# A change to a kernel

A Trainium2 kernel in Tile for eight cores. Each change is traced through the code before it is run; then its result is given, and at the end why.

## The inputs

From the reference program:

~~~python
D_MODEL = 1024
BATCH = 1
SEQ = 512
DEPTH = 1
GDN_HEADS = 8
GDN_HEAD_DIM = 128
GDN_WIDTH = GDN_HEADS * GDN_HEAD_DIM
GDN_CONV = 4
GDN_CHUNK = 64
SC_WIDTH = D_MODEL
SC_CONV = 3
N_EXPERTS = 32
TOP_K = 4
D_FF = D_MODEL
SWIGLU_LIMIT = 7.0
SWIGLU_ALPHA = 1.702
MOE_BLOCK = 128
NORM_EPS = 1e-6
IN_SPLITS = (3 * GDN_WIDTH, GDN_WIDTH, GDN_HEADS, GDN_HEADS, SC_WIDTH, SC_WIDTH, SC_WIDTH, D_MODEL, D_MODEL)
D_IN = 4 * GDN_WIDTH + 2 * GDN_HEADS + 3 * SC_WIDTH + 2 * D_MODEL
kernel_name = 'hybrid_gdn_shortconv_moe_block'
_drawn_inputs = setup_float32
def setup_float32(seed: int = 0) -> dict:
    key = jax.random.key(0)
    ks = jax.random.split(key, 20)
    f32 = jnp.float32
    L = DEPTH
    def nrm(k, shape, fan_in):
        return jax.random.normal(k, shape, f32) * (fan_in ** -0.5)
    def gain(k, shape):
        return 1.0 + 0.02 * jax.random.normal(k, shape, f32)
    def small(k, shape):
        return 0.01 * jax.random.normal(k, shape, f32)
    dt = jnp.exp(jax.random.uniform(ks[6], (L, GDN_HEADS), f32, math.log(1e-3), math.log(1e-1)))
    return {
        'x': jax.random.normal(ks[0], (BATCH, SEQ, D_MODEL), f32),
        'norm_mix_g': gain(ks[1], (L, D_MODEL)),
        'w_in': nrm(ks[2], (L, D_MODEL, D_IN), D_MODEL),
        'gdn_conv_w': nrm(ks[3], (L, GDN_CONV, 3 * GDN_WIDTH), GDN_CONV),
        'gdn_A_log': jnp.log(jax.random.uniform(ks[4], (L, GDN_HEADS), f32, 1.0, 16.0)),
        'gdn_dt_bias': dt + jnp.log(-jnp.expm1(-dt)),
        'gdn_norm_g': gain(ks[5], (L, GDN_HEAD_DIM)),
        'w_o_gdn': nrm(ks[7], (L, GDN_WIDTH, D_MODEL), GDN_WIDTH),
        'sconv_w': nrm(ks[8], (L, SC_CONV, SC_WIDTH), SC_CONV),
        'w_o_sconv': nrm(ks[9], (L, SC_WIDTH, D_MODEL), SC_WIDTH),
        'w_mix_out': nrm(ks[10], (L, D_MODEL, D_MODEL), D_MODEL),
        'norm_ffn_g': gain(ks[11], (L, D_MODEL)),
        'w_router': nrm(ks[12], (L, D_MODEL, N_EXPERTS), D_MODEL),
        'b_router': small(ks[13], (L, N_EXPERTS)),
        'w_gate_up': nrm(ks[14], (L, N_EXPERTS, D_MODEL, 2 * D_FF), D_MODEL),
        'b_gate_up': small(ks[15], (L, N_EXPERTS, 2 * D_FF)),
        'w_down': nrm(ks[16], (L, N_EXPERTS, D_FF, D_MODEL), D_FF),
        'b_down': small(ks[17], (L, N_EXPERTS, D_MODEL)),
        'norm_final_g': gain(ks[18], (D_MODEL,)),
    }
def setup_float32(seed=0):
    import zlib
    import numpy as np
    out = dict(_drawn_inputs(seed))
    spreads = {}
    factors = {'b_gate_up': 8.0, 'b_down': 8.0, 'norm_final_g': 2.911}
    for name, (base, spread) in spreads.items():
        noise = np.random.default_rng([zlib.crc32(name.encode()), seed]).standard_normal(out[name].shape)
        drawn = base * np.exp(spread * noise) if base else spread * noise
        out[name] = __import__('jax').numpy.asarray(drawn.astype(out[name].dtype))
    for name, factor in factors.items():
        out[name] = (out[name] * factor).astype(out[name].dtype)
    return out
def setup_inputs():
    return {k: jnp.asarray(v).astype(jnp.bfloat16) for k, v in setup_float32(0).items()}
~~~

## The kernel

This version passes the check below. Parts that the changes do not touch are left out, as marked.

~~~python
from contextlib import ExitStack
import concourse.bass as bass
import concourse.tile as tile
from concourse import mybir
AX = ("core_a", "core_b", "hbm")
F32 = mybir.dt.float32
F16 = mybir.dt.float16
BF = mybir.dt.bfloat16
I32 = mybir.dt.int32
ALU = mybir.AluOpType
ACTF = mybir.ActivationFunctionType
GROUPS = [list(range(8))]
CAP = 96
WIN = 64
N1 = 20
N2 = 8
DEP = mybir.DependencyInfo(mybir.DependencyClass.Sync, mybir.DependencyReason.DATA)
NWARM = 18
NEG = -30000.0
EPS = 1e-6
def input_shard_spec():
    return {
        "gdn_A_log": (None, AX),
        "gdn_dt_bias": (None, AX),
        "sconv_w": (None, None, AX),
        "w_o_gdn": (None, None, AX),
        "w_o_sconv": (None, None, AX),
        "w_gate_up": (None, AX, None, None),
        "b_gate_up": (None, AX, None),
        "w_down": (None, AX, None, None),
    }
def kernel(tc, ins, outs):
    nc = tc.nc
    V, A, P, T, SP = nc.vector, nc.scalar, nc.gpsimd, nc.tensor, nc.sync
    ET = mybir.EngineType
    x_d = ins["x"][0]
    w_in = ins["w_in"][0]
    out = outs[0][0]
    pid = nc.partition_id()
    with ExitStack() as st:
# ... lines 41 to 48 left out
        ps = st.enter_context(tc.psum_pool(name="ps", bufs=8))
        def bank(shape, dtype=F32, name="pb"):
            return ps.tile(shape, dtype, tag="bank", name=name)
        sco = per.tile([128, 2, 8, 512], F16, name="sco")
        scall, oall = sco[:, 0], sco[:, 1]
        mrgT = per.tile([128, 8, 64], F16, name="mrgT")
        xpk = per.tile([64, 2, 512], F16, name="xpk")
        wpk = per.tile([64, 32], F16, name="wpk")
        xall = [per.tile([128, 4, 512], F16, name=f"xall{n}") for n in range(2)]
        wall = per.tile([128, 4, 32], F16, name="wall")
        pall = sco[:, 0].bitcast(BF)
        fall = sco[:, 1].bitcast(BF)
        coll = st.enter_context(tc.collective(
            replica_groups=GROUPS, sems=10,
            shared_outs=[sco[:], mrgT[:], xall[0][:], xall[1][:], wall[:]]))
        st.enter_context(tc.manual_schedule(engines={ET.PE, ET.Activation, ET.DVE, ET.SP}))
        def xchg(i, dst, src, **kw):
            inc = coll.remote_dma_broadcast_einops(dst, src, remote_sem=coll.sems[i], **kw)
            coll.wait_inc(coll.sems[i], inc, acquire=[dst])
        rows = cst.tile([32, 128], BF, name="rows")
        rows2 = cst.tile([64, 128], BF, name="rows2")
        warm = tmp.tile([128, 512], BF, name="warm", bufs=1)
# ... lines 71 to 73 left out
        for t in range(4):
            xt = mx.tile([128, 1024], BF, name=f"xin{t}", tag="xr", bufs=4)
            SP.dma_start(out=xt[:], in_=x_d[t * 128:(t + 1) * 128, :])
            xin.append(xt)
        dums = cst.tile([128, 1], F32, name="dums")
        V.memset(dums[:], 0.0)
        dumo = cst.tile([128, 1], F32, name="dumo")
        A.activation(dumo[:], dums[:], ACTF.Softplus)
        al = cst.tile([128, 2], BF, name="al")
        rowg = cst.tile([8, 128], BF, name="rowg")
        SP.dma_start(out=rowg[:], in_=ins["norm_mix_g"][0].rearrange("(k p) -> k p", p=128))
        offs = dict(q=0, k=1024, v=2048, z=3072, xs=4112, gb=5136, gc=6160, gA=7184, gB=8208)
        wb = {}
        def load_w(n):
            wb[n] = wp.tile([128, 8, 128], BF, name=f"w_{n}", tag="wblk", bufs=11)
            SP.dma_start(out=wb[n][:], in_=w_in[:, bass.ds(pid * 128 + offs[n], 128)].rearrange("(k p) c -> p k c", p=128))
        load_w("k")
        wab = wp.tile([128, 8, 2, 8], BF, name="wab")
        SP.dma_start(out=wab[:], in_=w_in[:, 4096:4112].rearrange("(k p) (s c) -> p k s c", p=128, s=2))
        SP.dma_start(out=rows[8:20], in_=ins["gdn_conv_w"][0].rearrange("j (b c) -> (j b) c", c=1024)[:, bass.ds(pid * 128, 128)])
        SP.dma_start(out=al[:, 0:1], in_=ins["gdn_A_log"][0:1, 0:1].to_broadcast([128, 1]))
        SP.dma_start(out=al[:, 1:2], in_=ins["gdn_dt_bias"][0:1, 0:1].to_broadcast([128, 1]))
        load_w("v")
        SP.dma_start(out=rows[20:23], in_=ins["sconv_w"][0])
        SP.dma_start(out=rows[23:24], in_=ins["gdn_norm_g"][0:1])
        SP.dma_start(out=rows[24:32], in_=ins["norm_ffn_g"][0].rearrange("(k p) -> k p", p=128))
        for n in ["q", "xs", "gc", "gb", "z", "gA", "gB"]:
            load_w(n)
        SP.dma_start(out=rows2[:], in_=ins["b_gate_up"][0].rearrange("e (m c) -> (e m) c", c=128))
        xown = per.tile([64, 1024], BF, name="xown")
        SP.dma_start(out=xown[:], in_=x_d[bass.ds(pid * 64, 64), :])
        wr = per.tile([128, 8, 32], BF, name="wr")
        SP.dma_start(out=wr[:], in_=ins["w_router"][0].rearrange("(k p) c -> p k c", p=128))
        brt = per.tile([64, 32], BF, name="brt")
        SP.dma_start(out=brt[:], in_=ins["b_router"][0:1].to_broadcast([64, 32]))
        wog = wp.tile([128, 8, 128], BF, name="wog")
        wos = wp.tile([128, 8, 128], BF, name="wos")
        SP.dma_start(out=wos[:], in_=ins["w_o_sconv"][0].rearrange("(k p) c -> p k c", p=128))
        SP.dma_start(out=wog[:], in_=ins["w_o_gdn"][0].rearrange("(k p) c -> p k c", p=128))
        g3 = per.tile([128, 512], BF, name="g3")
        bdn = per.tile([64, 512], BF, name="bdn")
        chunks, cdma = {}, []
        order = [(0, j) for j in range(8)]
        for e in range(4):
            order += [(e + 1, j) for j in range(8) if e < 3] + [(e, 8 + j) for j in range(4)]
        def load_chunk(pool, i, on=None):
            e, j = order[i]
            if j < 8:
                c = pool.tile([128, 2048], BF, name=f"wgu{e}_{j}", tag="wch")
                d = SP.dma_start(out=c[:], in_=ins["w_gate_up"][0, e, j * 128:(j + 1) * 128, :])
            else:
                c = pool.tile([128, 2, 1024], BF, name=f"wdn{e}_{j}", tag="wch")
                d = SP.dma_start(out=c[:], in_=ins["w_down"][0, e].rearrange("(k p) c -> p k c", p=128)[:, 2 * (j - 8):2 * (j - 8) + 2, :])
            chunks[(e, j)] = c
            cdma.append(d)
            gate(d, cdma[-4] if len(cdma) > 3 else None)
            gate(d, on)
        nload = [0]
        def load(n, on=None):
            for _ in range(n):
                i = nload[0]
                nload[0] += 1
                load_chunk(wch1 if i < N1 or (i - N1) % (N1 + N2) >= N2 else wch2[0], i, on)
        def gate(d, on):
            if on is not None:
                tc.add_manual_dep(d.ins, on.ins.name, DEP)
        def diag(dtype, name, n=128, val=1.0):
            t = cst.tile([n, n], dtype, name=name)
            P.memset(t[:], 0.0)
            P.affine_select(out=t[:], in_=t[:], compare_op=ALU.not_equal, fill=val, base=0,
                            pattern=[[-1, n]], channel_multiplier=1)
            return t
        idf = diag(F32, "idf")
        triu = cst.tile([128, 128], F32, name="triu")
        P.memset(triu[:], 1.0)
        P.affine_select(out=triu[:], in_=triu[:], compare_op=ALU.is_ge, fill=0.0, base=0,
                        pattern=[[1, 128]], channel_multiplier=-1)
        ioh = cst.tile([128, 2, WIN], F16, name="ioh")
        P.iota(ioh[:, 0], pattern=[[1, WIN]], base=1, channel_multiplier=0, allow_small_or_imprecise_dtypes=True)
        P.iota(ioh[:, 1], pattern=[[-1, WIN]], base=WIN, channel_multiplier=0, allow_small_or_imprecise_dtypes=True)
        pwc = cst.tile([128, 4, 4], F32, name="pwc")
        for i, v in enumerate([-0.5, -1.0, 0.5, 2.718281828459045]):
            V.memset(pwc[:, i], v)
        onesf = cst.tile([128, 128], F32, name="onesf")
        V.memset(onesf[:], 1.0)
        onesh = cst.tile([128, 128], BF, name="onesh")
        V.memset(onesh[:], 1.0)
        idh = cst.tile([128, 128], F16, name="idh")
        V.tensor_copy(idh[:], idf[:])
        idb = cst.tile([128, 128], BF, name="idb")
        V.tensor_copy(idb[:], idf[:])
        tris = cst.tile([128, 128], BF, name="tris")
        V.tensor_sub(tris[:], triu[:], idf[:])
        id4 = mx.tile([128, 4, 128], F16, name="id4")
        mT4 = mx.tile([128, 4, 128], BF, name="mT4", tag="c5")
        blk4 = mx.tile([128, 4, 128], F16, name="blk4", tag="c7")
        off4 = mx.tile([128, 4, 128], F16, name="off4", tag="c8")
# ... lines 171 to 174 left out
        V.tensor_scalar(mT4[:, 0], triu[:], -1.0, -NEG, op0=ALU.add, op1=ALU.mult)
        for t_, s_ in ((id4, idh[:]), (mT4, mT4[:, 0]), (blk4, blk4[:, 0]), (off4, off4[:, 0])):
            for c in range(0 if t_ is id4 else 1, 4):
                P.tensor_copy(t_[:, c], s_)
        wu_p = bank([128, 512], name="wu_p")
        for i in range(NWARM):
            T.matmul(wu_p[:], lhsT=warm[:, 0:128], rhs=warm[:], start=True, stop=True)
        g_p = bank([128, 8], BF, name="g_p")
        T.transpose(g_p[:], rowg[:], idb[:8, :8])
        gcol = cst.tile([128, 8], F32, name="gcol")
        colv = cst.tile([128, 32], F32, name="colv")
        rT_p = []
        def load_colv_pe():
            rT_p.append(bank([128, 32], BF, name="rT_p"))
            T.transpose(rT_p[0][:], rows[:], idb[:32, :32])
        dgs = {}
        def build_dg(eng, n, taps, col0, step):
            t = mx.tile([128, 4, 128], F16, name=f"dg_{n}", tag=dict(k="c2", v="c3", q="c4", s="c13")[n])
            for j in range(taps):
                eng.tensor_scalar(t[:, j], idh[:], colv[:, col0 + step * j:col0 + step * j + 1], None, op0=ALU.mult)
            dgs[n] = t
        def powr(dst, src, which):
            n = src.shape[1]
            P.tensor_tensor(dst, src, pwc[:src.shape[0], which, 0:n], op=ALU.pow)
        ssx = cst.tile([128, 4], F32, name="ssx")
        ssx2 = cst.tile([128, 1], F32, name="ssx2")
        rx = cst.tile([128, 4], F32, name="rx")
        dgx = mx.tile([128, 4, 128], F16, name="dgx", tag="c1")
        junk = mx.tile([128, 1024], BF, name="junk", tag="jA")
        junk2 = mx.tile([128, 1024], BF, name="junk2", tag="jB")
        xT = mx.tile([128, 8, 512], F16, name="xT")
        pv = V.partition_id()
        wabs = cst.tile([128, 8, 2], BF, name="wabs")
# ... lines 208 to 218 left out
        for t in range(4):
            V.tensor_scalar(dgx[:, t], idh[:], rx[:, t:t + 1], None, op0=ALU.mult)
        V.tensor_copy(wabs[:], wab[:, :, :, bass.ds(pv, 1)].rearrange("p k s o -> p k (s o)"))
        def warmup(n):
            wu = bank([128, 512], name="wu_p")
            for _ in range(n):
                T.matmul(wu[:], lhsT=warm[:, 0:128], rhs=warm[:], start=True, stop=True)
        for j in range(2):
            for kb in range(4):
                pt = bank([128, 2, 256], name="xT_p")
                for ki in range(2):
                    k = 2 * kb + ki
                    for ti in range(2):
                        T.matmul(pt[:, ki, ti * 128:(ti + 1) * 128], lhsT=xin[2 * j + ti][:, k * 128:(k + 1) * 128], rhs=dgx[:, 2 * j + ti], start=True, stop=True)
                k = 2 * kb
                A.activation(xT[:, k, j * 256:(j + 1) * 256], pt[:, 0], ACTF.Copy, scale=gcol[:, k:k + 1])
                V.tensor_scalar(xT[:, k + 1, j * 256:(j + 1) * 256], pt[:, 1], gcol[:, k + 1:k + 2], None, op0=ALU.mult)
        alf = cst.tile([128, 2], F32, name="alf")
        V.tensor_copy(alf[:], al[:])
        neA = cst.tile([128, 1], F32, name="neA")
        P.tensor_tensor(neA[:], pwc[:, 3, 0:1], alf[:, 0:1], op=ALU.pow)
        V.tensor_scalar(neA[:], neA[:], -1.0, None, op0=ALU.mult)
        def proj(n):
            p = bank([128, 512], name=f"p_{n}")
            for k in range(8):
                T.matmul(p[:], lhsT=wb[n][:, k], rhs=xT[:, k], start=(k == 0), stop=(k == 7))
            return p
        def conv(n, taps, src):
            p = bank([128, 512], name=f"c_{n}")
            for j in range(taps):
                T.matmul(p[:], lhsT=dgs[n][:, j], rhs=src[:, j:j + 512], start=(j == 0), stop=(j == taps - 1))
            return p
        def t4(name, tag=None, bufs=None):
            return mx.tile([128, 4, 128], F16, name=name, tag=tag or name, bufs=bufs)
        def pads(n, w):
            pr = mx.tile([128, 516], F16, name=f"pr_{n}", tag=f"pr_{n}")
            P.memset(pr[:, 0:w], 0.0)
            return pr
        prk, prv, prq, prs = pads("k", 3), pads("v", 3), pads("q", 3), pads("s", 2)
        warmup(6)
        ab_p = bank([128, 4, 2], name="ab_p")
        for c in range(4):
            for k in range(8):
                T.matmul(ab_p[:, c], lhsT=xT[:, k, c * 128:(c + 1) * 128], rhs=wabs[:, k], start=(k == 0), stop=(k == 7))
        spl = cst.tile([128, 4], F32, name="spl")
        A.activation(spl[:], ab_p[:, :, 0], ACTF.Softplus, bias=alf[:, 1:2])
        tb = cst.tile([128, 4], F32, name="tb")
# ... lines 266 to 268 left out
        gg = cst.tile([128, 4], F32, name="gg")
        V.tensor_scalar(gg[:], spl[:], neA[:], None, op0=ALU.mult)
        tgs = mx.tile([128, 4, 128], F32, name="tgs", tag="jB")
# ... lines 272 to 275 left out
        beta = cst.tile([128, 4], F32, name="beta")
        V.tensor_scalar(beta[:], tb[:], 0.5, 0.5, op0=ALU.mult, op1=ALU.add)
        A.activation(prk[:, 3:515], pk[:], ACTF.Copy)
        gc_p = bank([128, 4], name="gc_p")
        T.matmul(gc_p[:], lhsT=triu[:], rhs=gg[:], start=True, stop=True)
        gb_p = bank([128, 4, 128], name="gb_p")
        for c in range(4):
            T.matmul(gb_p[:, c], lhsT=onesf[:], rhs=tgs[:, c], start=True, stop=True)
        ngc = cst.tile([128, 4], F32, name="ngc")
        V.tensor_scalar(ngc[:], gc_p[:], -1.0, None, op0=ALU.mult)
        dT = mx.tile([128, 4, 128], F32, name="dT", tag="jA")
        V.tensor_add(dT[:], gb_p[:], mT4[:])
        ekd = cst.tile([128, 4], F32, name="ekd")
# ... lines 289 to 293 left out
        def silu2(n, cp):
            th = tmp.tile([128, 512], F16, name=f"th_{n}", tag="th", bufs=1)
            A.activation(th[:], cp[:], ACTF.Tanh, scale=0.5)
            s = mx.tile([128, 512], F16, name=f"s_{n}", tag=dict(k="c11", v="c12").get(n, f"s_{n}"))
            V.scalar_tensor_tensor(s[:], in0=th[:], scalar=1.0, in1=cp[:], op0=ALU.add, op1=ALU.mult)
            return s
        DT = t4("DT", "c6")
        egb = mx.tile([128, 4, 128], F16, name="egb")
# ... lines 302 to 307 left out
        sqk = tmp.tile([128, 512], BF, name="sqk", tag="sq", bufs=1)
        V.tensor_mul(sqk[:], kT[:], kT[:])
        ss_p = bank([128, 8], name="ss_p")
        def ssum(i, s):
            for c in range(4):
                T.matmul(ss_p[:, i * 4 + c:i * 4 + c + 1], lhsT=s[:, c * 128:(c + 1) * 128], rhs=onesh[:, 0:1], start=True, stop=True)
# ... lines 314 to 319 left out
        ka = cst.tile([128, 4], F32, name="ka")
        V.tensor_scalar(ka[:], ss_p[:, 0:4], 4 * EPS, None, op0=ALU.add)
        rk2 = cst.tile([128, 4], F32, name="rk2")
        V.reciprocal(rk2[:], ka[:])
        vs = cst.tile([128, 4], F32, name="vs")
        powr(vs[:], ka[:], 2)
        V.tensor_mul(rk2[:], rk2[:], beta[:])
        AT = t4("AT0", "c16")
        for c in range(4):
            V.scalar_tensor_tensor(AT[:, c], in0=kk_p[:, c], scalar=rk2[:, c:c + 1], in1=DTa[:, c], op0=ALU.mult, op1=ALU.mult)
        TT = t4("TT0", "TT", 2)
# ... lines 331 to 334 left out
        PT = t4("PT", "c15")
        V.tensor_mul(PT[:], kk_p[:], DTb[:])
        NT = t4("NT", "c14")
        P.tensor_tensor(NT[:], PT[:], off4[:], op=ALU.mult)
        wmix = []
        def load_wmix(k0, k1):
            for k in range(k0, k1):
                w_ = wp.tile([128, 1024], BF, name=f"wmix{k}", tag="wblk", bufs=11)
                d = SP.dma_start(out=w_[:], in_=ins["w_mix_out"][0][k * 128:(k + 1) * 128, :])
                cdma.append(d)
                gate(d, cdma[-4])
                wmix.append(w_)
# ... lines 347 to 350 left out
        def fill(n=1):
            for _ in range(n):
                if fills:
                    fills.pop(0)()
        fv = {}
        def fproj(n, fin):
            def step(i):
                def f():
                    if i == 0:
                        fv["p_" + n] = bank([128, 512], name=f"p_{n}")
                    for k in (2 * i, 2 * i + 1):
                        T.matmul(fv["p_" + n][:], lhsT=wb[n][:, k], rhs=xT[:, k], start=(k == 0), stop=(k == 7))
                    if i == 3:
                        fin(fv["p_" + n])
                return f
            for i in range(4):
                fills.append(step(i))
        def evac_to(n, func=None, scale=1.0):
            def fin(p):
                t = mx.tile([128, 512], F16, name=f"e_{n}", tag=dict(xs="zs", gb="c10").get(n, f"e_{n}"))
                fv[n + "_i"] = A.activation(t[:], p[:], func or ACTF.Copy, scale=scale)
                fv[n] = t
            return fin
        fproj("xs", evac_to("xs"))
        def fin_gc(p):
            V.tensor_mul(prs[:, 2:514], p[:], fv["xs"][:])
        fproj("gc", fin_gc)
        ghalf = cst.tile([128, 1], F32, name="ghalf")
        V.tensor_scalar(ghalf[:], colv[:, 23:24], 0.5, None, op0=ALU.mult)
        def f_xo():
            xo_p = bank([128, 8, 64], BF, name="xo_p")
            for k in range(8):
                T.transpose(xo_p[:, k], xown[:, k * 128:(k + 1) * 128], idb[:64, :64])
            A.activation(xoT[:], xo_p[:], ACTF.Copy)
        xoT = mx.tile([128, 8, 64], F32, name="xoT", tag="jB")
        fproj("gb", evac_to("gb"))
        build_dg(V, "s", 3, 20, 1)
        def f_conv():
            scp = conv("s", 3, prs)
            sc = mx.tile([128, 512], F16, name="sc", tag="sc")
            d = V.tensor_mul(sc[:], scp[:], fv["gb"][:])
            load(1, d)
            xchg(0, scall, sc[:], repeat="R p f -> S p R f")
        fills.append(f_conv)
        def fin_z(p):
            t = mx.tile([128, 512], F16, name="e_z", tag="c9")
            A.activation(t[:], p[:], ACTF.Tanh, scale=0.5)
            zs = mx.tile([128, 512], F16, name="zs", tag="zs")
            V.scalar_tensor_tensor(zs[:], in0=t[:], scalar=1.0, in1=p[:], op0=ALU.add, op1=ALU.mult)
            fv["zs"] = zs
# ... lines 401 to 404 left out
        def tr4(src, name):
            p = bank([128, 4, 128], F16, name=name)
            for c in range(4):
                T.transpose(p[:, c], src[:, c], idh[:])
            return p
        def mm4(lhs, rhs, name):
            p = bank([128, 4, 128], name=name)
            for c in range(4):
                T.matmul(p[:, c], lhsT=lhs[:, c], rhs=rhs[:, c], start=True, stop=True)
            return p
        def addmm(lhs, rhs, add, name):
            p = bank([128, 4, 128], name=name + "p")
            t = t4(name, name[:2], 2 if name[:2] == "TT" else None)
            for c in range(4):
                T.matmul(p[:, c], lhsT=lhs[:, c], rhs=rhs[:, c], start=True, stop=(c < 2))
                if c >= 2:
                    T.matmul(p[:, c], lhsT=idh[:], rhs=add[:, c], start=False, stop=True)
            V.tensor_add(t[:, 0:2], p[:, 0:2], add[:, 0:2])
            A.activation(t[:, 2:4], p[:, 2:4], ACTF.Copy)
            return t
# ... lines 425 to 433 left out
        egc = cst.tile([128, 4], F32, name="egc")
        egl = cst.tile([128, 4], F32, name="egl")
        for lv in range(4):
# ... lines 437 to 443 left out
            if prev is not None:
                TT = addmm(prev, TT, TT, f"TT{lv}")
# ... lines 446 to 461 left out
            elif lv == 2:
                R0 = mx.tile([128, 4, 2, 128], F16, name="R0", tag="xr", bufs=4)
                aqT = mx.tile([128, 4, 2, 128], F16, name="aqT", tag="xr", bufs=4)
# ... lines 465 to 474 left out
        sqq = tmp.tile([128, 512], BF, name="sqq", tag="sq", bufs=1)
# ... lines 476 to 481 left out
        TT = addmm(prev, TT, TT, "TT4")
        ssum(1, sqq)
        rqe = cst.tile([128, 4], F32, name="rqe")
# ... lines 485 to 490 left out
        M, MT = t4("M", "c15"), t4("MT", "c2")
# ... lines 492 to 494 left out
        def apply(lhs, R, name):
            Rn = mx.tile([128, 4, 2, 128], F16, name=name, tag="xr", bufs=4)
            for hh in range(2):
                p = bank([128, 2, 2, 128], name=f"{name}p{hh}")
                for c in range(2):
                    T.matmul(p[:, c], lhsT=lhs[:, 2 * hh + c], rhs=R[:, 2 * hh + c], start=True, stop=True)
                if hh == 0:
                    V.tensor_copy(Rn[:, 0:2], p[:])
                else:
                    A.activation(Rn[:, 2:4], p[:], ACTF.Copy)
            return Rn
# ... lines 506 to 509 left out
        IMT = t4("IMT", "c3")
# ... lines 511 to 513 left out
        GT = addmm(M2, IMT, IMT, "GT")
        fill(2)
        UW = apply(GT, R1, "UW")
# ... lines 517 to 520 left out
        S = [None]
        def s_evac(c, sp):
            s = mx.tile([128, 128], F16, name=f"S{c + 1}")
            A.activation(s[:], sp[:], ACTF.Copy)
            S.append(s)
# ... lines 526 to 537 left out
        trq = bank([128, 128], name="trq")
        T.matmul(trq[:], lhsT=UW[:, 3, 1], rhs=aqT[:, 3, 1], start=True, stop=True)
        for c in (1, 2):
            V.scalar_tensor_tensor(AcT[:, c], in0=idh[:], scalar=egl[:, c:c + 1], in1=trp[:, c - 1, 0], op0=ALU.mult, op1=ALU.subtract)
        V.tensor_sub(QeT[:, 1:3], qg[:, 1:3], trp[:, :, 1])
        V.tensor_sub(QeT[:, 3], qg[:, 3], trq[:])
        o_p = [bank([128, 2, 128], name=f"o_p{j}") for j in range(2)]
        oraw = t4("oraw", "c7")
        sso = cst.tile([128, 4], F32, name="sso")
        ro = cst.tile([128, 4], F32, name="ro")
        dgo = t4("dgo", "c8")
        oT = mx.tile([128, 512], F16, name="oT", tag="c14")
        def o_mm(c):
            d = o_p[c // 2][:, c % 2]
            T.matmul(d, lhsT=aqT[:, c, 1], rhs=UW[:, c, 0], start=True, stop=(c == 0))
            if c > 0:
                T.matmul(d, lhsT=QeT[:, c], rhs=S[c][:], start=False, stop=True)
        def o_stat(c):
            jo = tmp.tile([128, 128], F32, name="jo", tag="jo")
            d = o_p[c // 2][:, c % 2]
            A.activation(jo[:], d, ACTF.Square, accum_out=sso[:, c:c + 1])
            V.tensor_copy(oraw[:, c], d)
        def o_pow(j):
            s_ = slice(2 * j, 2 * j + 2)
            V.scalar_tensor_tensor(sso[:, s_], in0=sso[:, s_], scalar=1.0 / 128, in1=rqe[:, s_], op0=ALU.mult, op1=ALU.add)
            powr(ro[:, s_], sso[:, s_], 0)
        def o_dg(j):
            for c in (2 * j, 2 * j + 1):
                V.tensor_scalar(dgo[:, c], idh[:], ro[:, c:c + 1], None, op0=ALU.mult)
        def o_out(j):
            oT_p = bank([128, 2, 128], name="oT_p")
            for c in range(2):
                T.matmul(oT_p[:, c], lhsT=oraw[:, 2 * j + c], rhs=dgo[:, 2 * j + c], start=True, stop=True)
            f_ = slice(256 * j, 256 * j + 256)
            d = V.scalar_tensor_tensor(oT[:, f_], in0=oT_p[:].rearrange("p c i -> p (c i)"), scalar=ghalf[:], in1=fv["zs"][:, f_], op0=ALU.mult, op1=ALU.mult)
            xchg(1 + j, oall[:, :, f_], oT[:, f_], repeat="R p f -> S p R f")
            if j == 1:
                load(3, d)
        def s_step(c):
            sp = bank([128, 128], name=f"S_p{c}")
            T.matmul(sp[:], lhsT=aqT[:, c, 0], rhs=UW[:, c, 0], start=True, stop=False)
            T.matmul(sp[:], lhsT=AcT[:, c], rhs=S[c][:], start=False, stop=True)
            s_evac(c, sp)
        o_mm(0)
# ... lines 582 to 601 left out
        wrf = mx.tile([128, 8, 32], F32, name="wrf", tag="xr", bufs=4)
        wrs = mx.tile([128, 8, 2, 32], F16, name="wrs", tag="c9")
# ... lines 604 to 606 left out
        m4 = cst.tile([64, 8], F32, name="m4")
        V.memset(m4[:], 3.0e38)
        def pos8(m):
            return 2 * (m % 4) + m // 4
        g2d = mx.tile([128, 8, 128], F16, name="g2d", tag="jA")
        for k in range(8):
            V.tensor_scalar(g2d[:, k], idh[:], colv[:, 24 + k:25 + k], None, op0=ALU.mult)
        fill(99)
        rT2_p = bank([128, 64], BF, name="rT2_p")
        T.transpose(rT2_p[:], rows2[:], idb[:64, :64])
        bcol = cst.tile([128, 64], F32, name="bcol")
# ... lines 618 to 621 left out
        mB = mx.tile([128, 512], F32, name="mB", tag="xr", bufs=4)
        V.scalar_tensor_tensor(mB[:], in0=fv["gB"][:], scalar=1.0, in1=yb_p[:], op0=ALU.add, op1=ALU.mult)
        mA = mx.tile([128, 512], F32, name="mA", tag="xr", bufs=4)
        mrg = mx.tile([128, 512], F16, name="mrg", tag="c10")
        for j in range(2):
            f_ = slice(256 * j, 256 * j + 256)
            ya_p = bank([128, 256], name="ya_p")
            for k in range(8):
                T.matmul(ya_p[:], lhsT=wog[:, k], rhs=oall[:, k, f_], start=(k == 0), stop=(k == 7))
            V.scalar_tensor_tensor(mA[:, f_], in0=fv["gA"][:, f_], scalar=1.0, in1=ya_p[:], op0=ALU.add, op1=ALU.mult)
            d = V.tensor_add(mrg[:, f_], mA[:, f_], mB[:, f_])
        xchg(3, mrgT[:], mrg[:].rearrange("p (s f) -> p s f", s=8), rearrange="R p S f -> S p R f")
        load(4, d)
# ... lines 635 to 638 left out
        hT = per.tile([128, 4, 2, 64], F32, name="hT")
        hTs = [mx.tile([128, 4, 2, 64], F16, name=f"hTs{i}", tag=f"c{12 + i}") for i in range(2)]
        for dst in (hTs[0], hT):
            for a in range(2):
                V.scalar_tensor_tensor(dst[:, :, a], in0=hp[:, 4 * a:4 * a + 4], scalar=0.5, in1=xoT[:, 4 * a:4 * a + 4], op0=ALU.mult, op1=ALU.add)
        hi, lo = (t[:].rearrange("p k a t -> p (k a) t") for t in hTs)
        sqh = mx.tile([128, 8, 64], F16, name="sqh", tag="c11")
        A.activation(sqh[:], hi, ACTF.Square)
        xps = []
        for n in range(2):
            xp = bank([64, 4, 128], name=f"xp{n}")
            for k in range(4):
                T.matmul(xp[:, k], lhsT=hi[:, pos8(4 * n + k)], rhs=g2d[:, 4 * n + k], start=True, stop=True)
            xps.append(xp)
        ssh_p = bank([64, 1], name="ssh_p")
        for k in range(8):
            T.matmul(ssh_p[:], lhsT=sqh[:, k], rhs=onesh[:, 0:1], start=(k == 0), stop=(k == 7))
        ssh = cst.tile([64, 1], F32, name="ssh")
        V.tensor_scalar(ssh[:], ssh_p[:], 1.0 / 1024, EPS, op0=ALU.mult, op1=ALU.add)
        r2 = cst.tile([64, 1], F32, name="r2")
        powr(r2[:], ssh[:], 0)
        V.tensor_sub(lo, hT[:].rearrange("p k a t -> p (k a) t"), hi)
        lg_p = bank([64, 32], name="lg_p")
        for k in range(8):
            for i in range(2):
                T.matmul(lg_p[:], lhsT=hi[:, pos8(k)], rhs=wrs[:, k, i], start=(k == 0 and i == 0), stop=False)
        for k in range(8):
            T.matmul(lg_p[:], lhsT=lo[:, pos8(k)], rhs=wrs[:, k, 0], start=False, stop=(k == 7))
        lg = cst.tile([64, 32], F32, name="lg")
        V.scalar_tensor_tensor(lg[:], in0=lg_p[:], scalar=r2[:], in1=brt[:], op0=ALU.mult, op1=ALU.add)
        for n in range(2):
            A.activation(xpk[:, n].rearrange("p (k d) -> p k d", k=4), xps[n][:], ACTF.Copy, scale=r2[:])
        xsz = dict(repeat="R (q p) f -> S (R p) q f", sizes=dict(q=4, p=16))
        xchg(4, xall[0][:], xpk[:, 0], **xsz)
        m8 = cst.tile([64, 8], F32, name="m8")
        V.max(m8[:], lg[:])
        nm = cst.tile([64, 1], F32, name="nm")
        V.tensor_scalar(nm[:], m8[:, 0:1], -1.0, None, op0=ALU.mult)
        ex = cst.tile([64, 32], F32, name="ex")
        A.activation(ex[:], lg[:], ACTF.Exp, bias=nm[:])
        V.tensor_copy(m4[:, 0:4], m8[:, 0:4])
        mr = cst.tile([64, 32], F32, name="mr")
        V.match_replace(mr[:], m4[:], lg[:], -3.0e38)
        msk = cst.tile([64, 32], F32, name="msk")
        V.tensor_tensor(msk[:], mr[:], lg[:], op=ALU.not_equal)
        em = cst.tile([64, 32], F32, name="em")
        sm = cst.tile([64, 1], F32, name="sm")
        V.scalar_tensor_tensor(em[:], in0=msk[:], scalar=1.0, in1=ex[:], op0=ALU.mult, op1=ALU.mult, accum_out=sm[:])
        rs = cst.tile([64, 1], F32, name="rs")
        V.reciprocal(rs[:], sm[:])
        V.tensor_scalar(wpk[:], em[:], rs[:], None, op0=ALU.mult)
        wpk2 = cst.tile([64, 64], F16, name="wpk2")
        wT = cst.tile([64, 2, 64], F16, name="wT")
        V.memset(wT[:], 0.0)
        xchg(5, wall[:], wpk[:], **xsz)
        xchg(9, xall[1][:], xpk[:, 1], **xsz)
        for j in range(2):
            V.tensor_copy(wpk2[:, 32 * j:32 * j + 32], wpk[:])
        warmup(9)
        wT_p = bank([64, 64], F16, name="wT_p")
        T.transpose(wT_p[:], wpk2[:], idh[:64, :64])
        A.activation(wT[0:32, 0], wT_p[0:32], ACTF.Copy)
        A.activation(wT[32:64, 1], wT_p[32:64], ACTF.Copy)
        g1.close()
        mx = st.enter_context(tc.sbuf_pool(name="mx2", bufs=1, reuse_waits="tile"))
        wch2.append(st.enter_context(tc.sbuf_pool(name="wch2", bufs=N2, reuse_waits="tile")))
        part = mx.tile([128, 4, 1024], BF, name="part")
        fin = mx.tile([128, 512], BF, name="fin")
        jh = mx.tile([128, 512], BF, name="jh")
        pair = mx.tile([128, 128], F32, name="pair")
        wl = cst.tile([128, 4, 4], F32, name="wl")
        mine = wall[:, :, bass.ds(pv * 4, 4)]
        mk = cst.tile([128, 16], BF, name="mk")
# ... lines 712 to 714 left out
        rk_p = bank([128, 16], name="rk_p")
        T.matmul(rk_p[:], lhsT=tris[:], rhs=mk[:], start=True, stop=False)
        mk4 = mk[:].rearrange("p (h a e) -> p h a e", h=2, a=2)
        T.matmul(rk_p[:].rearrange("p (h a e) -> p h a e", h=2, a=2)[:, :, 1], lhsT=onesh[:], rhs=mk4[:, :, 0], start=False, stop=True)
        ct_p = bank([128, 2, 4], name="ct_p")
        for a in range(2):
            T.matmul(ct_p[:], lhsT=onesh[:], rhs=mk4[:, :, a], start=(a == 0), stop=(a == 1))
        pos = cst.tile([128, 16], F32, name="pos")
        V.scalar_tensor_tensor(pos[:], in0=rk_p[:], scalar=1.0, in1=mk[:], op0=ALU.add, op1=ALU.mult)
        sel = mx.tile([128, 4, 4, WIN], F16, name="sel")
        for q in range(4):
            V.tensor_tensor(sel[:, q], ioh[:, q // 2].unsqueeze(1).to_broadcast([128, 4, WIN]), pos[:, q * 4:q * 4 + 4].unsqueeze(2).to_broadcast([128, 4, WIN]), op=ALU.is_equal)
        xg = mx.tile([128, 8, 4, CAP], F16, name="xg")
        for kg in range(2):
            xp_ = [bank([128, 4, CAP], name="xg_p") for _ in range(4)]
            for q in range(4):
                for w0, w1 in ((0, WIN),) if q < 2 else ((CAP - WIN, WIN), (WIN, CAP)) if q == 2 else ((CAP - WIN, CAP),):
                    if q < 2:
                        rh = sel[:, q]
                    else:
                        rh = sel[:, q, :, w0 - (CAP - WIN):w1 - (CAP - WIN)]
                    for k in range(4):
                        T.matmul(xp_[k][:, :, w0:w1], lhsT=xall[kg][:, q, k * 128:(k + 1) * 128], rhs=rh, start=(q == 0), stop=(q == 3))
            for k in range(4):
                if k % 2 == 0:
                    A.activation(xg[:, 4 * kg + k], xp_[k][:], ACTF.Copy)
                else:
                    V.tensor_copy(xg[:, 4 * kg + k], xp_[k][:])
        cnt = mx.tile([128, 2, 4], F32, name="cnt")
        V.tensor_copy(cnt[:], ct_p[:])
        full = mx.tile([128, 4], F32, name="full")
        hmax = mx.tile([128, 4], F32, name="hmax")
        fulli = mx.tile([128, 4], I32, name="fulli")
        fmax = mx.tile([128, 1], I32, name="fmax")
        wsp = mx.tile([128, 4, 4], F32, name="wsp")
        wmn = mx.tile([128, 4, 4], F32, name="wmn")
# ... lines 751 to 759 left out
        swT = mx.tile([128, 2, 4, 128], BF, name="swT")
        sws = {}
        def build_sw(e):
            if e % 2 == 0:
                sws[e // 2] = mx.tile([128, 4, 2, WIN], BF, name="sw", tag="sw", bufs=2)
            for q in range(4):
                V.tensor_scalar(sws[e // 2][:, q, e % 2], ioh[:, q // 2], pos[:, q * 4 + e:q * 4 + e + 1], wmn[:, q, e:e + 1], op0=ALU.is_equal, op1=ALU.mult)
        def build_swT(p):
            sp = bank([128, 4, 128], BF, name="swT_p")
            for q in range(4):
                T.transpose(sp[:, q], sws[p][:, q].rearrange("p e s -> p (e s)"), idb[:])
            A.activation(swT[:, p], sp[:], ACTF.Copy)
        yv = mx.tile([128, 2, 2, 1024], BF, name="yv")
        hid = {}
        def gate_up(e, hf):
            if hf == 0:
                hid[e] = mx.tile([128, 8, 2 * WIN], F16, name="hid", tag="hid", bufs=2)
            gp = bank([128, 4, CAP], name="gp")
            up = bank([128, 4, CAP], name="up")
            for (dst, base) in ((gp, 0), (up, 1024)):
                for m in range(4):
                    c0 = base + (hf * 4 + m) * 128
                    for k in range(8):
                        T.matmul(dst[:, m], lhsT=chunks[(e, k)][:, c0:c0 + 128], rhs=xg[:, k, e], start=(k == 0), stop=(k == 7))
            ga = mx.tile([128, 4, CAP], F16, name="ga", tag="ga", bufs=2)
            ua = mx.tile([128, 4, CAP], F16, name="ua", tag="ua", bufs=2)
            for m in range(4):
                b0 = e * 16 + hf * 4 + m
                V.tensor_scalar(ga[:, m], gp[:, m], bcol[:, b0:b0 + 1], 7.0, op0=ALU.add, op1=ALU.min)
            ht = mx.tile([128, 4, CAP], F16, name="ht", tag="ht", bufs=2)
            A.activation(ht[:], ga[:], ACTF.Tanh, scale=0.851)
            for m in range(4):
                b0 = e * 16 + hf * 4 + m
                A.activation(ua[:, m], up[:, m], ACTF.Identity, bias=bcol[:, b0 + 8:b0 + 9])
            V.tensor_scalar(ua[:], ua[:], 7.0, -7.0, op0=ALU.min, op1=ALU.max)
            V.scalar_tensor_tensor(ga[:], in0=ua[:], scalar=1.0, in1=ga[:], op0=ALU.add, op1=ALU.mult)
            for a in range(2):
                w_ = slice(a * (CAP - WIN), a * (CAP - WIN) + WIN)
                V.scalar_tensor_tensor(hid[e][:, hf * 4:hf * 4 + 4, a * WIN:(a + 1) * WIN], in0=ht[:, :, w_], scalar=1.0, in1=ga[:, :, w_], op0=ALU.add, op1=ALU.mult)
        def down(e):
            i, p = e % 2, e // 2
            for n in range(2):
                f_ = slice(n * 512, (n + 1) * 512)
                yp = bank([128, 512], name="yp")
                for k in range(8):
                    T.matmul(yp[:], lhsT=hid[e][:, k], rhs=chunks[(e, 8 + k // 2)][:, k % 2, f_], start=(k == 0), stop=(k == 7))
                for a in range(2):
                    A.activation(yv[64 * i:64 * i + 64, p, a, f_], yp[64 * a:64 * a + 64], ACTF.Copy, scale=0.5)
        def combine(n, p):
            f_ = slice(512 * n, 512 * n + 512)
            for q in range(4):
                cp = bank([128, 512], name="cp")
                pe_add = p == 1 and q % 2 == 1
                T.matmul(cp[:], lhsT=swT[:, p, q], rhs=yv[:, p, q // 2, f_], start=True, stop=not pe_add)
                if pe_add:
                    T.matmul(cp[:], lhsT=idb[:], rhs=part[:, q, f_], start=False, stop=True)
                if q % 2 == 1:
                    A.activation(part[:, q, f_], cp[:], ACTF.Copy)
                elif p == 1:
                    V.tensor_add(part[:, q, f_], cp[:], part[:, q, f_])
                else:
                    V.tensor_copy(part[:, q, f_], cp[:])
        class Spill:
            def __init__(self):
                def buf(pool, name, shape, dtype):
                    return pool.tile(shape, dtype, name=name, tag="wch")
                self.w = [buf(wch1, f"sp_w{j}", [128, 2048], BF) for j in range(8)]
                self.hid = [buf(wch2[0], f"sp_hid{j}", [128, 4, 512], F16) for j in range(2)]
                self.x = [buf(wch2[0], f"sp_x{j}", [128, 4, 512], F16) for j in range(2)]
                self.ga, self.ua, self.ht = (buf(wch2[0], f"sp_{n}", [128, 4, 512], F16) for n in ("ga", "ua", "ht"))
                for k in range(8):
                    xp = bank([128, 4, 128], name="xg_p")
                    for q in range(4):
                        T.matmul(xp[:, q], lhsT=xall[k // 4][:, q, k % 4 * 128:(k % 4 + 1) * 128], rhs=idh[:], start=True, stop=True)
                    A.activation(self.x[k // 4][:, k % 4], xp[:].rearrange("p q t -> p (q t)"), ACTF.Copy)
            def run(self, e):
                w = self.w
                for j in range(8):
                    SP.dma_start(out=w[j][:], in_=ins["w_gate_up"][0, e, j * 128:(j + 1) * 128, :])
                for hf in range(2):
                    for m in range(4):
                        for up in range(2):
                            c0 = 1024 * up + (hf * 4 + m) * 128
                            b0 = e * 16 + 8 * up + hf * 4 + m
                            gp = bank([128, 512], name="gp")
                            for k in range(8):
                                T.matmul(gp[:], lhsT=w[k][:, c0:c0 + 128], rhs=self.x[k // 4][:, k % 4], start=(k == 0), stop=(k == 7))
                            if up:
                                A.activation(self.ua[:, m], gp[:], ACTF.Identity, bias=bcol[:, b0:b0 + 1])
                            else:
                                V.tensor_scalar(self.ga[:, m], gp[:], bcol[:, b0:b0 + 1], 7.0, op0=ALU.add, op1=ALU.min)
                    A.activation(self.ht[:], self.ga[:], ACTF.Tanh, scale=0.851)
                    P.tensor_scalar(self.ua[:], self.ua[:], 7.0, -7.0, op0=ALU.min, op1=ALU.max)
                    P.tensor_scalar(self.ua[:], self.ua[:], 1.0, None, op0=ALU.add)
                    P.tensor_scalar(self.ht[:], self.ht[:], 1.0, None, op0=ALU.add)
                    P.tensor_tensor(self.ga[:], self.ga[:], self.ua[:], op=ALU.mult)
                    P.tensor_tensor(self.hid[hf][:], self.ht[:], self.ga[:], op=ALU.mult)
                wd = [w[j][:].rearrange("p (k c) -> p k c", k=2) for j in range(4)]
                for j in range(4):
                    SP.dma_start(out=wd[j], in_=ins["w_down"][0, e].rearrange("(k p) c -> p k c", p=128)[:, 2 * j:2 * j + 2, :])
                for q in range(4):
                    for n in range(2):
                        f_ = slice(n * 512, (n + 1) * 512)
                        yp = bank([128, 512], name="yp")
                        for k in range(8):
                            T.matmul(yp[:], lhsT=self.hid[k // 4][:, k % 4, q * 128:(q + 1) * 128], rhs=wd[k // 2][:, k % 2, f_], start=(k == 0), stop=(k == 7))
                        V.scalar_tensor_tensor(part[:, q, f_], in0=yp[:], scalar=wsp[:, q, e:e + 1], in1=part[:, q, f_], op0=ALU.mult, op1=ALU.add)
        V.memset(pair[:], 0.0)
        for a in range(2):
            for b in range(2):
                V.tensor_copy(pair[64 * a:64 * a + 64, 64 * b:64 * b + 64], idf[64 * a:64 * a + 64, 64 * a:64 * a + 64])
        gate_up(0, 0)
        build_sw(0)
        gate_up(0, 1)
        build_sw(1)
        gate_up(1, 0)
        build_sw(2)
        build_swT(0)
        down(0)
        gate_up(1, 1)
        build_sw(3)
        gate_up(2, 0)
        build_swT(1)
        down(1)
        gate_up(2, 1)
        for n in range(2):
            combine(n, 0)
        gate_up(3, 0)
        down(2)
        with tc.If(nc.values_load(fmax[0:1, 0:1], min_val=0, max_val=1) > 0):
            spill = Spill()
            for e in range(4):
                with tc.If(nc.values_load(fulli[0:1, e:e + 1], min_val=0, max_val=1) > 0):
                    spill.run(e)
        gate_up(3, 1)
        fp = bank([128, 512], name="fp")
        T.matmul(fp[:], lhsT=wT[:].rearrange("p a t -> p (a t)"), rhs=bdn[:], start=True, stop=False)
        for k in range(4):
            T.matmul(fp[:, k * 128:(k + 1) * 128], lhsT=hT[:, k].rearrange("p a t -> p (a t)"), rhs=idf[:], start=False, stop=False)
        down(3)
        for n in range(2):
            combine(n, 1)
            xchg(6 + n, pall[64 * n:64 * n + 64], part[:, :, 512 * n:512 * n + 512], rearrange="R (S p) q f -> S (q p) R f", sizes=dict(p=16))
        warmup(4)
        for r in range(8):
            T.matmul(fp[:], lhsT=idb[:], rhs=pall[:, r], start=False, stop=(r == 7))
        ssf = cst.tile([128, 1], F32, name="ssf")
        A.activation(jh[:], fp[:], ACTF.Square, accum_out=ssf[:])
        ssf_p = bank([128, 1], name="ssf_p")
        T.matmul(ssf_p[:], lhsT=pair[:], rhs=ssf[:], start=True, stop=True)
        V.tensor_scalar(ssf[:], ssf_p[:], 1.0 / 1024, EPS, op0=ALU.mult, op1=ALU.add)
        r3 = cst.tile([128, 1], F32, name="r3")
        powr(r3[:], ssf[:], 0)
        V.scalar_tensor_tensor(fin[:], in0=fp[:], scalar=r3[:], in1=g3[:], op0=ALU.mult, op1=ALU.mult)
        xchg(8, fall, fin[:], repeat="R p f -> S p R f")
        ov = out.rearrange("(r p) (a f) -> a p r f", p=64, a=2)
        for a in range(2):
            (SP if a == 0 else A).dma_start(out=ov[a], in_=fall[64 * a:64 * a + 64])
~~~

## The check

Each version is built for the chip and then run in the instruction-level simulator with its race detector on. The run must end, and the outputs must be finite and agree with the reference within bounds. A version can fail by a data race, a semaphore race, a deadlock, NaN or inf, wrong values, a read of memory that it has not written, or a refusal by the build. The simulator fills memory that was never written with NaN and refuses most reads of bytes that still belong to an earlier tile. Tile gives a tile its slot at its first write; tiles of one tag take their slots in the order in which the code first writes them, while other ready work may be reordered; a deadlock over slots is found when the kernel is built. The race detector takes semaphore waits and drains, with what follows from them, as order. Queue order serves between TensorE's matmuls and transposes, except in the row-tile case below; on another engine it does not order a compute instruction's write after an earlier compute instruction's read, whatever the distance. It also counts as data races, when nothing orders them, two engines on one PSUM bank and 32-partition quadrant, reads included; two matmuls from different row tiles of one tiling mode into one bank and quadrant; and two Pool instructions in which different Q7 cores both read or both write the same 16 partitions, the cores being counted from each operand's start partition. A wait on an engine's compute instruction covers its earlier compute instructions. Most reads of SBUF or PSUM bytes last written under another tensor's name are refused, padding included.

## Change 1, to the kernel above

~~~diff
--- before.py
+++ after.py
@@ -122,8 +122,8 @@
                 c = pool.tile([128, 2048], BF, name=f"wgu{e}_{j}", tag="wch")
                 d = SP.dma_start(out=c[:], in_=ins["w_gate_up"][0, e, j * 128:(j + 1) * 128, :])
             else:
-                c = pool.tile([128, 2, 1024], BF, name=f"wdn{e}_{j}", tag="wch")
-                d = SP.dma_start(out=c[:], in_=ins["w_down"][0, e].rearrange("(k p) c -> p k c", p=128)[:, 2 * (j - 8):2 * (j - 8) + 2, :])
+                c = pool.tile([128, 4, 512], BF, name=f"wdn{e}_{j}", tag="wch")
+                d = SP.dma_start(out=c[:], in_=ins["w_down"][0, e].rearrange("(a k p) (n c) -> n a p k c", p=128, n=2, a=2)[(j - 8) // 2, j % 2])
             chunks[(e, j)] = c
             cdma.append(d)
             gate(d, cdma[-4] if len(cdma) > 3 else None)
@@ -694,11 +694,7 @@
         xchg(9, xall[1][:], xpk[:, 1], **xsz)
         for j in range(2):
             V.tensor_copy(wpk2[:, 32 * j:32 * j + 32], wpk[:])
-        warmup(9)
-        wT_p = bank([64, 64], F16, name="wT_p")
-        T.transpose(wT_p[:], wpk2[:], idh[:64, :64])
-        A.activation(wT[0:32, 0], wT_p[0:32], ACTF.Copy)
-        A.activation(wT[32:64, 1], wT_p[32:64], ACTF.Copy)
+        warmup(7)
         g1.close()
         mx = st.enter_context(tc.sbuf_pool(name="mx2", bufs=1, reuse_waits="tile"))
         wch2.append(st.enter_context(tc.sbuf_pool(name="wch2", bufs=N2, reuse_waits="tile")))
@@ -724,6 +720,10 @@
         sel = mx.tile([128, 4, 4, WIN], F16, name="sel")
         for q in range(4):
             V.tensor_tensor(sel[:, q], ioh[:, q // 2].unsqueeze(1).to_broadcast([128, 4, WIN]), pos[:, q * 4:q * 4 + 4].unsqueeze(2).to_broadcast([128, 4, WIN]), op=ALU.is_equal)
+        wT_p = bank([64, 64], F16, name="wT_p")
+        T.transpose(wT_p[:], wpk2[:], idh[:64, :64])
+        A.activation(wT[0:32, 0], wT_p[0:32], ACTF.Copy)
+        A.activation(wT[32:64, 1], wT_p[32:64], ACTF.Copy)
         xg = mx.tile([128, 8, 4, CAP], F16, name="xg")
         for kg in range(2):
             xp_ = [bank([128, 4, CAP], name="xg_p") for _ in range(4)]
@@ -802,7 +802,7 @@
                 f_ = slice(n * 512, (n + 1) * 512)
                 yp = bank([128, 512], name="yp")
                 for k in range(8):
-                    T.matmul(yp[:], lhsT=hid[e][:, k], rhs=chunks[(e, 8 + k // 2)][:, k % 2, f_], start=(k == 0), stop=(k == 7))
+                    T.matmul(yp[:], lhsT=hid[e][:, k], rhs=chunks[(e, 8 + 2 * n + k // 4)][:, k % 4], start=(k == 0), stop=(k == 7))
                 for a in range(2):
                     A.activation(yv[64 * i:64 * i + 64, p, a, f_], yp[64 * a:64 * a + 64], ACTF.Copy, scale=0.5)
         def combine(n, p):
@@ -869,33 +869,33 @@
             for b in range(2):
                 V.tensor_copy(pair[64 * a:64 * a + 64, 64 * b:64 * b + 64], idf[64 * a:64 * a + 64, 64 * a:64 * a + 64])
         gate_up(0, 0)
+        gate_up(0, 1)
+        gate_up(1, 0)
         build_sw(0)
-        gate_up(0, 1)
         build_sw(1)
-        gate_up(1, 0)
-        build_sw(2)
-        build_swT(0)
         down(0)
         gate_up(1, 1)
+        build_swT(0)
+        gate_up(2, 0)
+        build_sw(2)
         build_sw(3)
-        gate_up(2, 0)
-        build_swT(1)
         down(1)
         gate_up(2, 1)
+        build_swT(1)
         for n in range(2):
             combine(n, 0)
         gate_up(3, 0)
+        gate_up(3, 1)
         down(2)
+        fp = bank([128, 512], name="fp")
+        T.matmul(fp[:], lhsT=wT[:].rearrange("p a t -> p (a t)"), rhs=bdn[:], start=True, stop=False)
+        for k in range(4):
+            T.matmul(fp[:, k * 128:(k + 1) * 128], lhsT=hT[:, k].rearrange("p a t -> p (a t)"), rhs=idf[:], start=False, stop=False)
         with tc.If(nc.values_load(fmax[0:1, 0:1], min_val=0, max_val=1) > 0):
             spill = Spill()
             for e in range(4):
                 with tc.If(nc.values_load(fulli[0:1, e:e + 1], min_val=0, max_val=1) > 0):
                     spill.run(e)
-        gate_up(3, 1)
-        fp = bank([128, 512], name="fp")
-        T.matmul(fp[:], lhsT=wT[:].rearrange("p a t -> p (a t)"), rhs=bdn[:], start=True, stop=False)
-        for k in range(4):
-            T.matmul(fp[:, k * 128:(k + 1) * 128], lhsT=hT[:, k].rearrange("p a t -> p (a t)"), rhs=idf[:], start=False, stop=False)
         down(3)
         for n in range(2):
             combine(n, 1)
~~~

### Trace

1. The hunks in order.
 - `load_chunk`: the w_down chunk becomes `[128, 4, 512]` from a new view, same tag "wch", same pools.
 - `warmup(9)` becomes `warmup(7)`. The `wT_p` bank, its transpose and two ACT copies move below the `sel` loop, after `g1.close()`.
 - `down`: rhs is now `chunks[(e, 8 + 2 * n + k // 4)][:, k % 4]`.
 - Main sequence: `gate_up`, `build_sw` and `build_swT` are reordered; `gate_up(3, 1)`, `fp` and its first five matmuls move ahead of the `tc.If`.

2. Does the new chunk hold what `down` multiplies? The view splits 1024 rows as a=2, k=4, p=128 and columns as n=2, c=512, then takes `[(j - 8) // 2, j % 2]`. So j=8 gives n0,a0; j=9 n0,a1; j=10 n1,a0; j=11 n1,a1. In `down`, n=0,k=0 reads chunk 8 row block 0; n=0,k=5 reads chunk 9, index 1, row block 4+1=5; n=1,k=7 reads chunk 11, index 3, row block 7. These match `hid[e][:, k]` and columns `f_`. The index agrees throughout.

3. Size and legality of that chunk: 4*512*2 = 4096 bytes, as 2*1024*2 was. Source dims are p, k, c with 1024-byte contiguous runs; the SBUF side steps partitions in dim 0 only, which the Trainium skill's DMA page requires. The rhs is a 512-column BF slice into one bank. `Spill` views its own `w[j]` tiles with `k=2` and its own DMAs, so the new layout does not reach it.

4. Does the moved transpose read something closed with `g1`? `wpk2` and `wT` come from `cst`, as do `idh` and `idb`; `cst.tile` still makes `wl` and `mk` after the close. `wpk2` is filled by the two `V.tensor_copy` lines, and `V.memset(wT[:], 0.0)` covers the quadrants the ACT copies leave out. Every byte of `wT` is written before the `fp` matmul.

5. Can `wT_p` starve banks? At that point `ct_p` is live until `V.tensor_copy(cnt[:], ct_p[:])`, after the xg loop. Then kg=0 takes four and kg=1 four: with `ct_p`, nine of eight. The last waits for a kg=0 evacuation, whose matmuls are already queued ahead on PE. `wT_p` is released by ACT copies queued before any xg copy and dependent only on the transpose. No cycle.

6. Rings in the new order. "hid" has two slots: hid0, hid1, then `gate_up(2, 0)` after `down(0)`, then `gate_up(3, 0)` after `down(1)`. "sw" has two slots and only two tiles. `build_swT(0)` follows `build_sw(1)`; `build_swT(1)` follows `build_sw(3)` and precedes `combine(n, 0)`, which needs only `swT[:, 0]`. `combine(n, 0)` follows `down(1)`, so `yv[:, 0]` is whole. "ga", "ua", "ht" end within each call.

7. Chunk slots. Indices 0..19 fill wch1; 20..27, expert 2's gate_up, go to wch2; 28..47 reuse wch1: (1,8..11), (3,0..7), (2,8..11), (3,8..11). Completion of `gate_up(0, 1)` frees eight, covering 28..35, so `down(1)` has its weights. `down(0)` and `gate_up(1, 1)` free twelve more, covering 36..47, before `gate_up(3, 0)`. SP never needs a slot freed by work that needs a later load. Remaining `load` calls stand in lines left out.

8. Spill slots: eight wch1 tiles. Formerly free at the If were (1,8..11) and (2,8..11), eight; now (3,0..7) are also done, since `gate_up(3, 1)` precedes it. wch2 needs seven of eight, all freed by `gate_up(2, 1)`. The move loosens this.

9. Is `fp` safe across the If? It holds one bank with an open group. Spill's `xg_p`, `gp` and `yp` are allocated in turn and evacuated, so seven banks suffice. The PSUM page says a `first_mm` matmul clears bits only in its own bank, and live tiles do not share one, so the partial sum survives. The same tile was already held over ten later bank allocations in `down(3)` and `combine`, which shows that reuse is not a strict rotation. `hT`, `bdn`, `idf` are written long before.

10. Does the skipped-or-taken spill still see the right `part`? It runs after `combine(n, 0)` and before `combine(n, 1)`; `down(3)` still follows it and reads hid3 and (3,8..11), which Spill does not claim. PE, ACT and DVE cross-engine pairs in the moved code are ordinary tile dependencies.

11. Weighing: no fault found. The riskiest access is `fp` accumulating on both sides of the conditional; its own bank and the later `start=False` on `pall` close it. The forecast is a pass, with small doubt over the builder's handling of an open bank across the If.

Verdict before the run: it passes the check (chance of passing: 92 in 100).

### Result

The version deadlocked.

~~~text
concourse.bass_interp.DeadlockException: Deadlock detected!
Tile xg_p_2177 (needed by I-2161, BassTileConditionalBlock from kernel.py::894) is waiting for a slot of tag 'bank' of pool 'ps' (bufs=8); only 1 of that tag's slots is held (by fp_2141), but this control-flow block can't start until as many are free as its body uses.
If the tiles on a line above must be live at the same time, raise bufs= for their tag or give some of them another tag.
Core 0, ins I-3342, InstMatmult from kernel.py::805 deadlocked waiting for instruction I-2161, BassTileConditionalBlock from kernel.py::894 to start in instruction I-3342
Core 0, ins I-3342, InstMatmult from kernel.py::805 deadlocked waiting for instruction I-3053, InstMatmult from kernel.py::865 to start in instruction I-3342
Core 0, ins I-3342, InstMatmult from kernel.py::805 deadlocked waiting for instruction I-2495, InstMatmult from kernel.py::865 to start in instruction I-3342
Core 0, ins I-3342, InstMatmult from kernel.py::805 deadlocked waiting for instruction I-2220, InstMatmult from kernel.py::833 to start in instruction I-3342
Core 0, ins I-3343, InstMatmult from kernel.py::805 deadlocked waiting for instruction I-2220, InstMatmult from kernel.py::833 to start in instruction I-3343
Core 0, ins I-3343, InstMatmult from kernel.py::805 deadlocked waiting for instruction I-3332, InstMatmult from /op
~~~

## Trying a fix

The message says that the conditional block at kernel.py::894 cannot start: its first bank tile, `xg_p`, needs a free slot of tag 'bank' (`bufs=8`), one slot is held by `fp`, and the block waits until as many are free as its body uses. With seven free, that need must be eight. `Spill()` allocates eight `xg_p` banks, then `gp` and `yp` in turn. Change 1 put `fp` and its five matmuls before the `tc.If`, while its last accumulation and its reads follow the block. So the block waits for `fp`, and `fp` for work behind the block; the `down(3)` matmul at kernel.py::805 waits for the block too. Step 9's seven banks were too few. With the body's need left at eight, a repair must leave no bank live across the `tc.If`. Opening `fp` directly after it does this, and leaves `gate_up(3, 1)` ahead. No other printed bank crosses the block.

~~~diff
--- before.py
+++ after.py
@@ -888,8 +888,4 @@
         gate_up(3, 1)
         down(2)
-        fp = bank([128, 512], name="fp")
-        T.matmul(fp[:], lhsT=wT[:].rearrange("p a t -> p (a t)"), rhs=bdn[:], start=True, stop=False)
-        for k in range(4):
-            T.matmul(fp[:, k * 128:(k + 1) * 128], lhsT=hT[:, k].rearrange("p a t -> p (a t)"), rhs=idf[:], start=False, stop=False)
         with tc.If(nc.values_load(fmax[0:1, 0:1], min_val=0, max_val=1) > 0):
             spill = Spill()
@@ -897,4 +893,8 @@
                 with tc.If(nc.values_load(fulli[0:1, e:e + 1], min_val=0, max_val=1) > 0):
                     spill.run(e)
+        fp = bank([128, 512], name="fp")
+        T.matmul(fp[:], lhsT=wT[:].rearrange("p a t -> p (a t)"), rhs=bdn[:], start=True, stop=False)
+        for k in range(4):
+            T.matmul(fp[:, k * 128:(k + 1) * 128], lhsT=hT[:, k].rearrange("p a t -> p (a t)"), rhs=idf[:], start=False, stop=False)
         down(3)
         for n in range(2):
~~~

Every bank written before the block is then evacuated by work ahead of it, so all eight can become free. Spill's eight w tiles find sixteen done wch1 slots, and its seven wch2 tiles fit in eight. The accumulation into `fp` keeps its order and its single `start=True`. The remaining risk is a second fault hidden by the build's stop, in the chunk layout, the moved transpose or the left-out loads; the trace's index check holds, so a pass is likely. Chance of passing: 91 in 100.

The patched version passed the check.

The run confirms that opening `fp` after the `tc.If` removes the deadlock, and that no second fault of the change fails the check; the patched version was not run on a chip. The patch cures the fault. It gives up only the early `fp` matmuls, while `gate_up(3, 1)` stays ahead. In the cause, `gp` and `yp` come from `run`, not from `Spill()`.

## Why change 1 failed

Tile starts this `If` only when its whole body's slots of tag 'bank' are free together, a rule that comes from the message; slots freed in turn inside this body did not bring its need below eight. The kernel before the change was protected by order: `fp` was first written after the conditional, and every bank written earlier had its last reader ahead of it.

On a chip. The build stops while the instructions are being ordered, so no program exists and nothing reaches a chip.

The trace in hindsight. Step 9 went wrong. It asked the right question about `fp` across the `If`, then said "Spill's `xg_p`, `gp` and `yp` are allocated in turn and evacuated, so seven banks suffice". That treats the body as straight-line code taking slots one at a time. Tile schedules everything inside an `If` as a discrete unit, which should have prompted a count of the slots that the whole body uses against those free at its start.

The comparison with `down(3)` and `combine` in step 9 is true of straight-line code but says nothing of the block's start, because those run outside any conditional. Step 8 counted "wch" slots at the `If`, but "bank" slots were never counted in that way. Step 11 named the open bank across the `If` as its doubt but rested the pass on the accumulation bits, which were not at issue.

To carry over. When a change makes a tile live across a Tile `If`, count the slots of its tag that the whole body uses and compare them with the slots left free at the block's start; do not assume that turnover inside the body brings the count below `bufs`. The count stops at `bufs`: this body writes more than eight bank tiles, yet it starts once all eight slots are free.
